# A change to a kernel

A Trainium2 kernel in Tile. Each change is traced through the code before it is run; then its result is given, and at the end why.

## The inputs

From the reference program:

~~~python
D_MODEL = 1024
BATCH = 1
SEQ = 1024
DEPTH = 1
N_HEADS_DIFF = 8
HEAD_DIM_DIFF = 64
V_DIM_DIFF = 2 * HEAD_DIM_DIFF
Q_BLOCK = 128
N_HEADS_GLA = 4
KEY_DIM_GLA = D_MODEL // 2 // N_HEADS_GLA
VAL_DIM_GLA = D_MODEL // N_HEADS_GLA
GLA_RANK = 16
GLA_TAU = 16.0
GLA_CHUNK = 64
N_GROUPS = 4
EXPERTS_PER_GROUP = 8
N_EXPERTS = N_GROUPS * EXPERTS_PER_GROUP
TOP_K_IN_GROUP = 2
D_EXPERT = D_MODEL // 2
MOE_BLOCK = 128
LN_EPS = 1e-5
DEEPNORM_ALPHA = (2.0 * DEPTH) ** 0.25
DEEPNORM_BETA = (8.0 * DEPTH) ** -0.25
W_QA = N_HEADS_DIFF * 2 * HEAD_DIM_DIFF
W_KA = N_HEADS_DIFF * 2 * HEAD_DIM_DIFF
W_VA = N_HEADS_DIFF * V_DIM_DIFF
W_QB = N_HEADS_GLA * KEY_DIM_GLA
W_KB = N_HEADS_GLA * KEY_DIM_GLA
W_VB = N_HEADS_GLA * VAL_DIM_GLA
W_GB = N_HEADS_GLA * VAL_DIM_GLA
W_AB = GLA_RANK
W_GATES = 2 * D_MODEL
IN_WIDTHS = (W_QA, W_KA, W_VA, W_QB, W_KB, W_VB, W_GB, W_AB, W_GATES)
D_IN = W_QA + W_KA + W_VA + W_QB + W_KB + W_VB + W_GB + W_AB + W_GATES
~~~

The reference program's inputs, by name, type and shape:

~~~text
x: float32 [1, 1024, 1024]
c: float32 [1, 1024]
w_ada: float32 [1, 1024, 6144]
b_ada: float32 [1, 6144]
w_in: float32 [1, 1024, 8208]
b_gates: float32 [1, 2048]
w_alpha: float32 [1, 16, 512]
b_alpha: float32 [1, 512]
lambda_q1: float32 [1, 64]
lambda_k1: float32 [1, 64]
lambda_q2: float32 [1, 64]
lambda_k2: float32 [1, 64]
diff_norm_g: float32 [1, 128]
gla_norm_g: float32 [1, 256]
w_branch_a: float32 [1, 1024, 1024]
w_branch_b: float32 [1, 1024, 1024]
w_out: float32 [1, 1024, 1024]
ln1_g: float32 [1, 1024]
ln1_b: float32 [1, 1024]
w_router_g: float32 [1, 1024, 4]
b_router_g: float32 [1, 4]
w_router_e: float32 [1, 1024, 32]
b_router_e: float32 [1, 32]
w_gate_e: float32 [1, 32, 1024, 512]
w_up_e: float32 [1, 32, 1024, 512]
w_down_e: float32 [1, 32, 512, 1024]
ln2_g: float32 [1, 1024]
ln2_b: float32 [1, 1024]
~~~

## The kernel

This version passes the check below. Parts that the changes do not touch are left out, as marked.

~~~python
from contextlib import ExitStack
import numpy as np
import concourse.bass as bass
import concourse.tile as tile
from concourse import mybir
from concourse.masks import make_identity
F32 = mybir.dt.float32
F32R = mybir.dt.float32r
BF = mybir.dt.bfloat16
I32 = mybir.dt.int32
U32 = mybir.dt.uint32
AF = mybir.ActivationFunctionType
ALU = mybir.AluOpType
AX = mybir.AxisListType
PSUM = bass.MemoryType.PSUM
# ... lines 16 to 28 stand in the diff
    return bass.AP(tensor=ap1.tensor, offset=ap1.offset, ap=[[0, n]] + [list(x) for x in ap1.ap])
def rstd(nc, pool, src, mhalf, name):
    st = pool.tile([128, 2, 6], F32, tag="st_bn", name=f"st_{name}")
    for j in range(2):
        nc.vector.bn_stats(st[:, j, :], src[:, j * 512:(j + 1) * 512])
    mv = pool.tile([128, 2], F32, tag="st_mv", name=f"mv_{name}")
    nc.vector.bn_aggr(mv, st)
    nc.vector.tensor_scalar(mv[:, 1:2], mv[:, 1:2], EPS, None, op0=ALU.add)
    rs = pool.tile([128, 1], F32, tag="st_rs", name=f"rs_{name}")
    nc.gpsimd.tensor_tensor(rs, mv[:, 1:2], mhalf, op=ALU.pow)
    return mv[:, 0:1], rs
def standardize(nc, pool, src, dst, mhalf, name, act=False):
# ... lines 41 to 46 left out
    else:
        nc.vector.tensor_scalar(dst, src, mu, rs, op0=ALU.subtract, op1=ALU.mult)
class Moe:
    def __init__(self, tc, ctx, early, cst, wr, br, rows):
# ... lines 51 to 53 left out
        dram = ctx.enter_context(tc.tile_pool(name="moe_dram", bufs=1, space=DRAM))
        self.u2d = dram.tile([1024, 1024], F32, name="u2d")
        self.yd = dram.tile([(NU + NOV) * 128, 1024], F32, name="yd")
        keep = ctx.enter_context(tc.tile_pool(name="moe_keep", bufs=1, reuse_waits="tile"))
        self.keep = keep
        early = early.enter_context(tc.tile_pool(name="moe_early", bufs=1, reuse_waits="tile"))
        self.wts = keep.tile([128, 8, 2], F32, name="wts")
        self.posi = keep.tile([128, 8, 2], I32, name="posi")
        self.idx = keep.tile([128, NU + NOV], I32, name="idx")
# ... lines 63 to 70 left out
        self.idxf = keep.tile([128, NF], F32, name="idxf")
        nc.gpsimd.memset(self.idxf, 0.0)
        self.xw = keep.tile([128, 8, 5], F32, name="xw")
        self.wrs = early.tile([128, 8, 36], F32, name="wrs"); nc.scalar.dma_start(self.wrs, wr)
        self.brs = early.tile([128, 36], F32, name="brs"); nc.scalar.dma_start(self.brs, bcast(br))
        iota = lambda t, pat, base, cm: nc.gpsimd.iota(t, pattern=pat, base=base, channel_multiplier=cm,
                                                       allow_small_or_imprecise_dtypes=True)
        self.ii = keep.tile([128, 128], F32, name="ii"); iota(self.ii, [[1, 128]], 0, 0)
        self.tri = early.tile([128, 128], BF, name="tri")
        nc.gpsimd.memset(self.tri, 1.0)
        nc.gpsimd.affine_select(self.tri, self.tri, pattern=[[1, 128]], base=0, channel_multiplier=-1,
                                compare_op=ALU.is_gt, fill=0.0)
        self.onesb = early.tile([128, 128], BF, name="onesb"); nc.gpsimd.memset(self.onesb, 1.0)
        self.tokid = keep.tile([128, 8], F32, name="tokid"); iota(self.tokid, [[128, 8]], 0, 1)
        self.dg = keep.tile([128, 4], F32, name="dg"); iota(self.dg, [[-1, 4]], 4, 0)
        self.de = keep.tile([128, 32], F32, name="de"); iota(self.de, [[-1, 32]], 32, 0)
        self.th8 = keep.tile([128, 8], F32, name="th8"); iota(self.th8, [[128, 8]], 0, 0)
        self.on32 = keep.tile([128, 32], F32, name="on32"); nc.gpsimd.memset(self.on32, 1.0)
# ... lines 89 to 95 stand in the diff
        for u in range(NOV):
            self.nc.sync.dma_start(self.yd[(NU + u) * 128:(NU + u + 1) * 128, :].rearrange("p (c d) -> p c d", d=256),
                                   zero.unsqueeze(1).to_broadcast([128, 4, 256]))
    def route(self, i0, i1, lgt, pr, pps):
        nc = self.nc
        V = nc.vector
        n = i1 - i0
        w = slice(i0, i1)
        def t(k, nm, dt=F32):
            return pr.tile([128, n, k], dt, tag=f"r_{nm}", name=f"r_{nm}{i0}", bufs=1)
        def each(a, k):
            return a.to_broadcast([128, n, k])
        def firstmax(vals, k, desc, nm, o):
            m, c = t(1, "m" + nm), t(k, "c" + nm)
            V.tensor_reduce(m, vals, axis=AX.X, op=ALU.max)
# ... lines 111 to 115 left out
            f = t(1, "f" + nm)
            V.tensor_reduce(f, c, axis=AX.X, op=ALU.max)
            V.tensor_tensor(o, c, each(f, k), op=ALU.is_equal)
            return m
        L = lgt[:, w]
        go = t(4, "go")
        gm = firstmax(L[:, :, 0:4], 4, self.dg, "g", go)
        V.tensor_scalar(go, go, 1.0, 1e30, op0=ALU.subtract, op1=ALU.mult)
# ... lines 124 to 131 left out
        V.tensor_tensor(A, o1, o2, op=ALU.add)
        pA = pps.tile([128, n + 1, 32], F32, tag="tr", name=f"pA{i0}")
# ... lines 134 to 140 left out
        V.tensor_tensor(self.xw[:, w, 0:4], L[:, :, 0:4], each(gm, 4), op=ALU.subtract)
        V.tensor_tensor(self.xw[:, w, 4:5], m2, m1, op=ALU.subtract)
    def forced(self, i0, i1, pr, pps):
        nc = self.nc
        V = nc.vector
        pf = pps.tile([128, NF], F32, tag="tr", name=f"pf{i0}")
        n = i1 - i0
        tk = pr.tile([128, n, NF], F32, tag="r_tk", name=f"r_tk{i0}")
        V.tensor_tensor(tk, self.o1[:, i0:i1, 0:NF], self.o2[:, i0:i1, 0:NF], op=ALU.add)
        V.tensor_tensor(tk, tk, self.tokid[:, i0:i1].unsqueeze(2).to_broadcast([128, n, NF]), op=ALU.mult)
        for e in range(NF):
# ... lines 152 to 155 left out
        V.tensor_tensor(self.idxf, pf, self.idxf, op=ALU.add)
        if i1 == 8:
            V.tensor_copy(self.idx[:, 0:NF], self.idxf)
    def weights(self, pr):
        nc = self.nc
        V = nc.vector
# ... lines 162 to 164 left out
        V.tensor_reduce(gs, xw[:, :, 0:4], axis=AX.X, op=ALU.add)
        ed = xw[:, :, 4]
        V.scalar_tensor_tensor(gs, ed, 1.0, gs, op0=ALU.add, op1=ALU.mult)
        V.reciprocal(self.wts[:, :, 0], gs)
        V.tensor_tensor(self.wts[:, :, 1], self.wts[:, :, 0], ed, op=ALU.mult)
    def place(self, p1, pr, pps):
        nc = self.nc
        V = nc.vector
        def t(shape, name, dt=F32):
# ... lines 174 to 176 left out
            r = pr.tile([128, n], dt, tag="hL" if n <= 512 else "xL", name=name, bufs=2 if n <= 512 else 3)
# ... lines 178 to 180 left out
        V.scalar_tensor_tensor(key, cnt, 32.0, self.de, op0=ALU.mult, op1=ALU.add)
        ks = key[:, NF:32]
        big = t([128, NS, NS], "bigc")
        V.tensor_tensor(big, ks.unsqueeze(1).to_broadcast([128, NS, NS]), ks.unsqueeze(2).to_broadcast([128, NS, NS]), op=ALU.is_gt)
        er = t([128, NS], "er")
        V.tensor_reduce(er, big, axis=AX.X, op=ALU.add)
        eqc = t([128, NS, NS], "eqc")
        iN = ii[:, 0:NS]
        V.tensor_tensor(eqc, er.unsqueeze(1).to_broadcast([128, NS, NS]),
                        iN.unsqueeze(2).to_broadcast([128, NS, NS]), op=ALU.is_equal)
        V.tensor_tensor(eqc, eqc, iN.unsqueeze(1).to_broadcast([128, NS, NS]), op=ALU.mult)
        eid = t([128, NS], "eid")
        V.tensor_reduce(eid, eqc, axis=AX.X, op=ALU.add)
        V.tensor_scalar(self.eidi[:, NF:32], eid[0:1, :], float(NF), None, op0=ALU.add)
        cap, base = t([128, 32], "cap"), t([128, 32], "base")
        V.memset(cap, 128.0)
# ... lines 197 to 209 stand in the diff
        exm = t([128, 32, 8], "exm")
        V.tensor_tensor(exm, ex.unsqueeze(2).to_broadcast([128, 32, 8]),
                        self.th8.unsqueeze(1).to_broadcast([128, 32, 8]), op=ALU.is_gt)
        nov = t([128, 32], "nov")
        V.tensor_reduce(nov, exm, axis=AX.X, op=ALU.add)
        ovc = t([128, 32], "ovc")
        V.tensor_tensor_scan(ovc, self.on32, nov, 0.0, op0=ALU.mult, op1=ALU.add)
        ob = t([128, 32], "ob")
        V.tensor_tensor(ob, ovc, nov, op=ALU.subtract)
        V.tensor_scalar(ob, ob, 128.0, float(NU * 128), op0=ALU.mult, op1=ALU.add)
        V.tensor_tensor(ob, ob, cap, op=ALU.subtract)
        V.tensor_tensor(ob, ob, base, op=ALU.subtract)
        P_ = t([128, 8, 32], "P_")
        b8 = lambda a: a.unsqueeze(1).to_broadcast([128, 8, 32])
        V.tensor_tensor(P_, self.rank, b8(cap), op=ALU.is_ge)
        V.tensor_tensor(P_, P_, b8(ob), op=ALU.mult)
        V.tensor_tensor(P_, P_, self.rank, op=ALU.add)
        V.tensor_tensor(P_, P_, b8(base), op=ALU.add)
        pos = t([128, 8, 2], "pos")
        pm = t([128, 8, 32], "pm")
        for j, o in enumerate((self.o1, self.o2)):
            V.tensor_tensor(pm, P_, o, op=ALU.mult)
            V.tensor_reduce(pos[:, :, j], pm, axis=AX.X, op=ALU.add)
        V.tensor_copy(self.posi, pos)
        blk, off = t([128, 8, 2], "blk", I32), t([128, 8, 2], "off", I32)
        V.tensor_scalar(blk, self.posi, 7, None, op0=ALU.logical_shift_right)
        V.tensor_scalar(off, self.posi, 127, None, op0=ALU.bitwise_and)
# ... lines 237 to 239 left out
        W = NU + NOV
# ... lines 241 to 245 left out
        ptb = pps.tile([128, W], F32, tag="tr", name="ptb")
        for h in range(2):
            oh = pr.tile([128, 8, 128], F32, tag="xH", name=f"oh{h}", bufs=3)
# ... lines 249 to 252 left out
        V.tensor_copy(self.idx[:, NF:], ptb[:, NF:])
# ... lines 254 to 258 left out
        V.tensor_reduce(ove, ovx, axis=AX.X, op=ALU.add)
        V.tensor_scalar(ove, ove, 31.0, None, op0=ALU.min)
        V.tensor_copy(self.ovei, ove[0:1, :])
    def experts(self, wg, wu, wd, g2d, out, ln2_g, ln2_b, x1d):
        tc, nc = self.tc, self.nc
        V, S = nc.vector, nc.scalar
        ident, mhalf = self.cst["ident"], self.cst["mhalf"]
        idx, yd, u2d = self.idx, self.yd, self.u2d
        MM = nc.tensor.matmul
        wx, wp = ExitStack(), ExitStack()
        wr_ = ExitStack()
        praw = wr_.enter_context(tc.tile_pool(name="raw", bufs=1, reuse_waits="tile"))
        n_raw = 0
        phl = wx.enter_context(tc.tile_pool(name="hl", bufs=3, reuse_waits="tile", side="right"))
        def load(e, which, nm, pool=None, halves=(0, 1), fixed={}):
            src, n = ((wg, 512), (wu, 512), (wd, 1024))[which]
            res = []
            for q in halves:
                nonlocal n_raw
                if q in fixed:
                    raw = fixed[q]
                else:
                    tag, n_raw = "raw" if pool else f"raw{n_raw % NRAW}", n_raw + 1
                    raw = (pool or praw).tile([128, 2048], F32, tag=tag, name=f"raw{nm}_{which}{q}")
                s = src[e:e + 1] if isinstance(e, int) else src[bass.DynSlice(e, 1)]
                nc.sync.dma_start(raw, s[:, q].rearrange("o p n -> p (o n)"))
                res.append((raw, n))
            return res
        def split(half, pool=None):
            raw, n = half
            H = (pool or phl).tile([128, 2048], F32R, tag="wH", name="wH")
            L = (pool or phl).tile([128, 2048], F32R, tag="wL", name="wL")
            for g in range(2):
                s = slice(g * 1024, (g + 1) * 1024)
# ... lines 293 to 304 stand in the diff
        pgu = wp.enter_context(tc.tile_pool(name="pgu", bufs=4, space=PSUM, reuse_waits="tile"))
        py = wp.enter_context(tc.tile_pool(name="py", bufs=2, space=PSUM, reuse_waits="tile"))
        ptr = wp.enter_context(tc.tile_pool(name="ptr", bufs=2, space=PSUM, reuse_waits="tile"))
        g2 = pc.tile([128, 1024], F32, name="g2")
        g2h = pc.tile([128, 512], F32, name="g2h")
        g2q = pc.tile([128, 256], F32, name="g2q")
        def g2_loads():
            nc.gpsimd.dma_start(g2, bcast(g2d))
            for c in range(2):
                nc.gpsimd.dma_start(g2h[c * 64:c * 64 + 64], bcast(g2d[c * 512:c * 512 + 512], 64))
            for c in range(4):
                nc.gpsimd.dma_start(g2q[c * 32:c * 32 + 32], bcast(g2d[c * 256:c * 256 + 256], 32))
        def gather(ixcol, nm):
            xg = px.tile([128, 1024], F32, tag="xg", name=f"xg{nm}")
            self.last_gather = nc.gpsimd.indirect_dma_start(out=xg, out_offset=None, in_=u2d,
                                         in_offset=bass.IndirectOffsetOnAxis(ap=ixcol, axis=0),
                                         bounds_check=1023, oob_is_err=False)
            return xg
        def x_T(xg, nm):
            for h in range(2):
                pt = ptr.tile([128, 4, 128], F32, tag="tr", name=f"tr{nm}_{h}")
                for k in range(4):
                    nc.tensor.transpose(pt[:, k, :], xg[:, (h * 4 + k) * 128:(h * 4 + k + 1) * 128], ident)
                yield slice(h * 4, h * 4 + 4), pt
        def x_hl(u, xg=None):
            if xg is None:
                xg = gather(idx[:, u:u + 1] if isinstance(u, int) else u, f"u{u}" if isinstance(u, int) else "ov")
            H = px.tile([128, 8, 128], F32R, tag="xH", name="xH", bufs=3)
            L = px.tile([128, 8, 128], F32R, tag="xL", name="xL", bufs=3)
            for s, pt in x_T(xg, f"u{u}" if isinstance(u, int) else "ov"):
                S.copy(H[:, s, :], pt)
                V.tensor_tensor(L[:, s, :], pt, H[:, s, :].bitcast(F32), op=ALU.subtract)
            return H, L
        def x_small(u, xg=None):
            if xg is None:
                xg = gather(idx[:, u:u + 1], f"u{u}")
            T = pxs.tile([128, 8, 128], F32, tag="xT", name=f"xT{u}")
# ... lines 342 to 352 stand in the diff
            w = split(half(0, 0), pool)
            yield
            ps = [[None] * n, [None] * n]
            hs = []
            order = ((0, 0), (0, 1), (1, 0), (1, 1), (2, 0))
            for j, (m, q) in enumerate(order[:4]):
                after = split(half(*order[j + 1]), pool)
# ... lines 360 to 395 stand in the diff
            for m_ in range(2):
                p = pgu.tile([128, 512], F32, tag="gu", name="pf")
                for q, (r, n) in enumerate(raws[m_]):
                    for k in range(4):
                        MM(p, T[:, q * 4 + k, :], r[:, k * 512:k * 512 + 512], start=q + k == 0, stop=q + k == 4)
                ps.append(p)
            h = px.tile([128, 512], F32, tag="sg", name="hf", bufs=4)
            S.activation(h, ps[0], AF.Silu)
            V.tensor_tensor(h, ps[1], h, op=ALU.mult)
            pt = ptr.tile([128, 4, 128], F32, tag="tr", name="trf")
            for k in range(4):
                nc.tensor.transpose(pt[:, k, :], h[:, k * 128:(k + 1) * 128], ident)
            hT = px.tile([128, 4, 128], F32, tag="hH", name="hTf")
            S.copy(hT, pt)
            d = raws[2]
            ys = px.tile([128, 1024], F32, tag="ys", name="ysf")
            for c in range(2):
                yp = py.tile([128, 512], F32, tag="y", name="ypf")
                for k in range(4):
                    o = (k % 2) * 1024 + c * 512
                    MM(yp, hT[:, k, :], d[k // 2][0][:, o:o + 512], start=k == 0, stop=k == 3)
                V.tensor_tensor(ys[:, c * 512:c * 512 + 512], yp, g2[:, c * 512:c * 512 + 512], op=ALU.mult)
            nc.gpsimd.dma_start(ydst, ys)
        def small64(r, half, xs, c0, p0):
            T = xs()
            yield
            ps = pgu.tile([128, 512], F32, tag="gu", name=f"ps{r}")
            for k in range(8):
                if k % 4 == 0:
                    a, b = half(0, k // 4)[0], half(1, k // 4)[0]
                x = T[:, k, c0:c0 + 64]
                s = slice((k % 4) * 512, (k % 4) * 512 + 512)
# ... lines 428 to 431 left out
            sg = px.tile([128, 512], F32, tag="sg", name=f"sg{r}", bufs=4)
            S.activation(sg[64:128, :], ps[0:64, :], AF.Silu)
            h = px.tile([64, 512], F32, tag="sg", name=f"h{r}", bufs=4)
            V.tensor_tensor(h, ps[64:128, :], sg[64:128, :], op=ALU.mult)
            pt = ptr.tile([128, 4, 64], F32, tag="tr", name=f"trh{r}")
            for k in range(4):
                nc.tensor.transpose(pt[:, k, :], h[:, k * 128:(k + 1) * 128], ident[0:64, 0:64])
            hT = px.tile([128, 4, 64], F32, tag="hH", name=f"hT{r}")
            V.tensor_copy(hT, pt)
            yield
            d = [half(2, 0), half(2, 1)]
            yp = pgu.tile([128, 512], F32, tag="gu", name=f"yp{r}")
            for k in range(4):
                for c in range(2):
                    o = (k % 2) * 1024 + c * 512
                    MM(yp[c * 64:c * 64 + 64, :], hT[:, k, :], d[k // 2][0][:, o:o + 512], start=k == 0, stop=k == 3)
            ys = px.tile([128, 512], F32, tag="ys", name=f"ys{r}")
            V.tensor_tensor(ys, yp, g2h, op=ALU.mult)
            for c in range(2):
                nc.gpsimd.dma_start(yd[p0:p0 + 64, c * 512:c * 512 + 512], ys[c * 64:c * 64 + 64, :])
            yield
        def small32(r, half, xs, c0, p0, st=nc.gpsimd):
            T = xs()
            yield
            ps = pgu.tile([128, 256], F32, tag="gu", name=f"ps{r}")
            for k in range(8):
                if k % 4 == 0:
                    ab = half(0, k // 4)[0], half(1, k // 4)[0]
                x = T[:, k, c0:c0 + 32]
# ... lines 461 to 465 left out
            sg = px.tile([128, 256], F32, tag="sg", name=f"sg{r}", bufs=4)
            S.activation(sg[64:128, :], ps[0:64, :], AF.Silu)
            h = px.tile([64, 256], F32, tag="sg", name=f"h{r}", bufs=4)
            V.tensor_tensor(h, ps[64:128, :], sg[64:128, :], op=ALU.mult)
            pt = ptr.tile([128, 2, 64], F32, tag="tr", name=f"trh{r}")
            for k in range(2):
                nc.tensor.transpose(pt[:, k, :], h[:, k * 128:(k + 1) * 128], ident[0:64, 0:64])
            hT = px.tile([128, 2, 64], F32, tag="hH", name=f"hT{r}")
            V.tensor_copy(hT, pt)
            yield
            d = [half(2, 0), half(2, 1)]
            yp = pgu.tile([128, 256], F32, tag="gu", name=f"yp{r}")
            for k in range(4):
                hk = hT[:, k % 2, (k // 2) * 32:(k // 2) * 32 + 32]
                for c in range(4):
                    o = (k % 2) * 1024 + c * 256
                    MM(yp[c * 32:c * 32 + 32, :], hk, d[k // 2][0][:, o:o + 256], start=k == 0, stop=k == 3)
            ys = px.tile([128, 256], F32, tag="ys", name=f"ys{r}")
            V.tensor_tensor(ys, yp, g2q, op=ALU.mult)
# ... lines 485 to 506 stand in the diff
            if after:
# ... lines 508 to 527 stand in the diff
                if cur is None:
                    cur = placed(r)
                    next(cur)
                for j in range(steps):
                    if j == steps - 1 and n + 1 < len(rs):
                        ahead = placed(rs[n + 1])
                        next(ahead)
                    next(cur)
# ... lines 536 to 551 stand in the diff
            rows = phl.tile([128, 2, 1024], F32, tag="wH", name="l2")
            for j, src in enumerate((ln2_g, ln2_b)):
                nc.sync.dma_start(rows[:, j], bcast(src))
                l2.append(rows[:, j])
            for i in range(0, 4, 2):
                t = phl.tile([128, 2, 1024], F32, tag="wL", name=f"x1f{i}")
                nc.sync.dma_start(t, x1d[i * 128:(i + 2) * 128, :].rearrange("(c p) d -> p c d", p=128))
                xts[i], xts[i + 1] = t[:, 0], t[:, 1]
        for r in (NS - 3, NS - 2):
            whole_of(placed(r))
        whole_of(placed(NS - 1, last_loads, st=nc.scalar))
        lg, lb = l2
        wr_.close()
        self.weights(pc)
        dg = []
        for j in range(2):
            t = pxs.tile([128, 8, 128], F32, tag="xT", name=f"dg{j}")
            for i in range(8):
                V.tensor_scalar(t[:, i, :], ident, self.wts[:, i, j:j + 1], None, op0=ALU.mult)
            dg.append(t)
# ... lines 572 to 574 left out
        with tc.For_i(0, n_ov, 1) as it:
            e = nc.sync.value_load(self.ovei[0:1, bass.DynSlice(it, 1)], min_val=0, max_val=31)
            ixc = px.tile([128, 1], I32, tag="ixc", name="ixc")
            nc.sync.dma_start(ixc, idx[:, bass.DynSlice(it + NU, 1)])
            whole_of(big(lambda m, q: load(e, m, "ov", prov, halves=(q,))[0], lambda: [x_hl(ixc)],
                [yd.rearrange("(u p) d -> u p d", p=128)[bass.DynSlice(it + NU, 1)].rearrange("o p d -> p (o d)")], st=nc.sync, pool=prov))
# ... lines 581 to 584 left out
        ys = {}
        def y_rows(i):
            ys[i] = []
            for j in range(2):
                y = pf.tile([128, 1024], F32, tag=f"y{j}", name=f"y{j}_{i}", bufs=6)
                nc.gpsimd.indirect_dma_start(out=y, out_offset=None, in_=yd,
                                             in_offset=bass.IndirectOffsetOnAxis(ap=self.posi[:, i, j:j + 1], axis=0),
                                             bounds_check=(NU + NOV) * 128 - 1, oob_is_err=False)
                ys[i].append(y)
        pf2 = fin.enter_context(tc.tile_pool(name="finp", bufs=4, space=PSUM, reuse_waits="tile"))
        order = (4, 5, 6, 7, 0, 1, 2, 3)
        for n, i in enumerate(order):
            for m in order[n:n + 4] if n == 0 else order[n + 3:n + 4]:
                y_rows(m)
            y0, y1 = ys[i]
            ps = pf2.tile([128, 1024], F32, tag="ps", name=f"fs{i}")
            sm = pf.tile([128, 4], F32, tag="sm", name=f"sm{i}")
            terms = [(dg[0][:, i, :], y0), (dg[1][:, i, :], y1)]
            if i > 3:
                terms.insert(0, (ident, xts[i]))
            for k, (w, y) in enumerate(terms):
                for c in range(2):
                    s = slice(c * 512, c * 512 + 512)
                    MM(ps[:, s], w, y[:, s], start=k == 0, stop=y is y1)
# ... lines 609 to 623 left out
def mixer(tc, A, cst, x1d, rowsd, moe, keep):
    nc = tc.nc
    V, S, PE, G = nc.vector, nc.scalar, nc.tensor, nc.gpsimd
    MM = PE.matmul
    ident, mhalf = cst["ident"], cst["mhalf"]
    mctx = ExitStack()
    dram = mctx.enter_context(tc.tile_pool(name="mx_dram", bufs=1, space=DRAM))
# ... lines 631 to 640 left out
    ps_tr = mctx.enter_context(tc.tile_pool(name="ps_tr", bufs=1, space=PSUM, reuse_waits="tile"))
    ps_pv = mctx.enter_context(tc.tile_pool(name="ps_pv", bufs=1, space=PSUM, reuse_waits="tile"))
    pc = mctx.enter_context(tc.tile_pool(name="mxc", bufs=1, reuse_waits="tile"))
    cc = pc.tile([128, 8], F32, name="cc"); S.dma_start(cc, A["c_col"])
    ones = pc.tile([128, 128], F32, name="ones"); V.memset(ones, 1.0)
    onesr = pc.tile([128, 128], F32R, name="onesr"); V.tensor_copy(onesr, ones)
    colb = pc.tile([128, 48], F32, name="colb"); S.dma_start(colb, A["b_ada_col"])
    cond = pc.tile([128, 8], F32, name="cond")
    V.tensor_scalar(cond, cc, -1.0, 85.0, op0=ALU.mult, op1=ALU.min)
    S.activation(cond, cond, AF.Exp)
    V.tensor_scalar(cond, cond, 1.0, None, op0=ALU.add)
    V.reciprocal(cond, cond)
    V.tensor_tensor(cond, cond, cc, op=ALU.mult)
# ... lines 654 to 658 left out
    def split(raw, H, L):
        S.copy(H, raw)
        V.tensor_tensor(L, raw, H.bitcast(F32), op=ALU.subtract)
    wlast = [None]
    def wchunk(src, nm):
        raw = pw.tile([128, 8, 128], F32, tag="wr", name=f"wr_{nm}", bufs=3)
        wlast[0] = nc.sync.dma_start(raw, src)
        H = pw.tile([128, 8, 128], F32R, tag="wH", name=f"wH_{nm}", bufs=2)
        L = pw.tile([128, 8, 128], F32R, tag="wL", name=f"wL_{nm}", bufs=2)
        split(raw, H, L)
        return H, L
    def projT(ps, w, half):
        H, L = w
        s = slice(half * 512, half * 512 + 512)
# ... lines 673 to 676 left out
    st = ExitStack()
    pa = st.enter_context(tc.tile_pool(name="start", bufs=2, reuse_waits="tile"))
    p1 = st.enter_context(tc.tile_pool(name="start1", bufs=1, reuse_waits="tile"))
    xs, was = [], []
    def wa_load(k):
        wa = pa.tile([128, 8, 2, 128], F32, tag="wa", name=f"wa{k}", bufs=3)
        nc.sync.dma_start(wa, A["w_ada_sc"][k])
        was.append(wa)
    def x_load(i):
        xn = p1.tile([128, 1024], F32, tag=f"xn{i}", name=f"xn{i}")
        nc.sync.dma_start(xn, A["x"][i * 128:(i + 1) * 128, :])
        xs.append(xn)
# ... lines 689 to 692 left out
    for i in range(8):
        xlast = standardize(nc, pa, xs[i], xs[i], mhalf, f"x{i}", act=True)
# ... lines 695 to 699 left out
        raw = pw.tile([128, 512], F32, tag="wr", name=f"wvr{c}_{k}", bufs=3)
        wlast[0] = nc.sync.dma_start(raw, A["wv"][c, :, k, :])
        split(raw, wv[c][k][:, 0, :], wv[c][k][:, 1, :])
    def mmv(ps, c, k, i):
        t = slice(i * 128, i * 128 + 128)
# ... lines 705 to 707 left out
    def v_evac(ps, c, i):
        if c >= 2:
            o = pa.tile([128, 512], F32, tag="veH", name=f"ve{c}_{i}")
            S.copy(o, ps)
# ... lines 712 to 714 left out
        H = pa.tile([128, 512], F32R, tag="veH", name=f"veH{c}_{i}")
        L = pa.tile([128, 512], F32R, tag="veL", name=f"veL{c}_{i}")
        split(ps, H, L)
        for T, D in ((H, vdH), (L, vdL)):
            nc.gpsimd.dma_start(D[c * 4:c * 4 + 4, :, i, :].rearrange("h p d -> p h d"),
                              T.rearrange("p (h d) -> p h d", d=128))
# ... lines 721 to 727 left out
    def ada_row(m):
        j, c = divmod(m, 2)
# ... lines 730 to 744 left out
    def u_cols(k):
        pad = ps_pv.tile([128, 2], F32, tag="pv", name=f"pad{k}")
        for m in range(2):
            if k in accs:
                MM(pad[:, m:m + 1], accs[k][:, m, :], ones[:, 0:1], start=True, stop=True)
                continue
# ... lines 751 to 753 left out
        with tc.issue_after(xlast.ins):
# ... lines 755 to 757 left out
        for h in range(2):
            pt = ps_tr.tile([128, 512], F32, tag="tr", name=f"ptx{k}_{h}")
            for i in range(4):
                PE.transpose(pt[:, i * 128:i * 128 + 128], xs[h * 4 + i][:, k * 128:k * 128 + 128], ident)
            s = slice(h * 512, h * 512 + 512)
            S.activation(u32[:, s], pt, AF.Identity, bias=shc[:, 0:1], scale=shc[:, 1:2])
        split(u32, uH[k], uL[k])
    wv_load(0, 0)
    for k in range(9):
        if k < 8:
            if k < 7:
                wa_load(k + 1)
                if k >= KP:
                    with tc.issue_after(xlast.ins):
# ... lines 772 to 777 left out
    gatb = pc.tile([128, 16], F32, name="gatb"); S.dma_start(gatb, A["b_gates_col"])
    albb = pc.tile([128, 4], F32, name="albb"); S.dma_start(albb, A["b_alpha_col"])
    dgc = pc.tile([128, 1], F32, name="dgc"); S.dma_start(dgc, A["diff_g_col"])
    ggc = pc.tile([128, 2], F32, name="ggc"); S.dma_start(ggc, A["gla_g_col"])
# ... lines 782 to 788 left out
    V.tensor_reduce(ls, lpr, axis=AX.X, op=ALU.add)
# ... lines 790 to 792 left out
    V.tensor_scalar(lam, lam, 0.2, None, op0=ALU.add)
    lab = pc.tile([128, 1], F32, name="lab")
    V.tensor_scalar(lab, lam, -1.0, None, op0=ALU.mult)
    V.tensor_tensor(lab, lab, lam, op=ALU.max)
    V.tensor_scalar(lab, lab, 1.0, None, op0=ALU.max)
    V.tensor_scalar(lab.bitcast(U32), lab.bitcast(U32), 0x7F800000, None, op0=ALU.bitwise_and)
# ... lines 799 to 805 left out
    V.tensor_scalar(sthr, sig, FMAX, sig, op0=ALU.mult, op1=ALU.mult)
    seps = pc.tile([128, 1], F32, name="seps")
    V.tensor_scalar(seps, sig, EPS, sig, op0=ALU.mult, op1=ALU.mult)
    V.tensor_scalar(dgc, dgc, 0.8, None, op0=ALU.mult)
# ... lines 810 to 813 left out
        ps = ps_pj.tile([128, 512], F32, tag="pj", name=f"v0_{i}")
# ... lines 815 to 833 left out
    at = ExitStack()
    pb = at.enter_context(tc.tile_pool(name="att", bufs=2, reuse_waits="tile"))
    p1 = at.enter_context(tc.tile_pool(name="att1", bufs=1, reuse_waits="tile"))
    def gates(n):
        w = wchunk(A["wgt"][n], f"g{n}")
        for half in range(2):
# ... lines 840 to 847 left out
        for half in range(2):
# ... lines 849 to 859 left out
        for half in range(2):
# ... lines 861 to 874 left out
        for half in range(2):
# ... lines 876 to 879 left out
        for half in range(2):
# ... lines 881 to 884 left out
    def head(h, B, SQ, SK, kL):
# ... lines 886 to 890 left out
        for P in range(4):
            at_ = []
            for i in (2 * P, 2 * P + 1):
# ... lines 894 to 896 left out
                for c in range(2):
# ... lines 898 to 905 left out
                    nm = pb.tile([128, 1], F32, tag="nm", name=f"nm{h}_{i}{c}", bufs=4)
# ... lines 907 to 916 left out
            nk = 2 * P + 2
            for g in range(P + 1):
                pt = ps_tr.tile([128, 512], F32, tag="tr", name=f"pta{h}_{P}{g}")
                last = g == P
                w = 384 if last else 512
                for kk in range(2):
                    kb = 2 * g + kk
                    for qi in range(2):
                        if last and kk == 1 and qi == 0:
                            continue
                        c0 = 256 if (last and kk == 1) else kk * 256 + qi * 128
# ... lines 928 to 941 left out
        for half in range(2):
# ... lines 943 to 968 left out
    nh = 8
# ... lines 970 to 972 left out
        V.tensor_scalar(B0, B0, 0.5, None, op0=ALU.mult)
# ... lines 974 to 986 left out
    p1 = gl.enter_context(tc.tile_pool(name="gla1", bufs=1, reuse_waits="tile"))
# ... lines 988 to 993 left out
    for half in range(2):
        s = slice(half * 512, half * 512 + 512)
        ps = ps_pj.tile([32, 512], F32, tag="pj", name=f"ab{half}")
# ... lines 997 to 1005 left out
    V.tensor_scalar(si, si, 31, None, op0=ALU.bitwise_and)
# ... lines 1007 to 1010 left out
    V.tensor_scalar(df, df, 0.0, None, op0=ALU.is_ge)
    for hs in lev:
        a_ = p1.tile([128, 32], F32, tag="ma", name=f"ma{hs}")
        b_ = p1.tile([128, 32], F32, tag="mb", name=f"mb{hs}")
        V.tensor_scalar(a_, xf, float(hs), None, op0=ALU.is_ge)
        V.tensor_scalar(b_, xf, float(2 * hs if hs else 1), None, op0=ALU.is_lt)
        V.tensor_tensor(a_, a_, b_, op=ALU.mult)
        V.tensor_tensor(a_, a_, df, op=ALU.mult)
# ... lines 1019 to 1023 left out
        for half in range(2):
# ... lines 1025 to 1038 left out
    def gcore(h, qT, kT, cum, vb):
        def fresh(tag, bufs=1):
# ... lines 1041 to 1046 left out
        for li, hs in enumerate((64, 32) + lev):
# ... lines 1048 to 1064 left out
                p = ps_tr.tile([64, 8, 64], F32, tag="tr", name=f"p64_{h}")
# ... lines 1066 to 1069 left out
                p = ps_tr.tile([128, 8, 32], F32, tag="tr", name=f"p32_{h}")
# ... lines 1071 to 1089 left out
        S.activation(kh, kh, AF.Exp, scale=1.0 / 16)
        V.tensor_tensor(kh, kh, kT, op=ALU.mult)
        S.activation(qh, cum, AF.Exp, scale=1.0 / 16)
        V.tensor_tensor(qh, qh, qT, op=ALU.mult)
# ... lines 1094 to 1096 left out
        for g in range(2):
            pt = ps_tr.tile([128, 4, 128], F32, tag="tr", name=f"ptk{h}_{g}")
# ... lines 1099 to 1103 left out
        st = None
        for c in range(8):
# ... lines 1106 to 1114 left out
            if c < 7:
                pu = ps_tr.tile([128, 256], F32, tag="tr", name=f"pu{h}_{c}")
                MM(pu, khn[:, c, :], vb[:, c, :], start=True, stop=True)
                sn = pg.tile([128, 256], F32, tag="st", name=f"st{h}_{c}")
# ... lines 1119 to 1122 left out
                st = sn
        for half in range(2):
# ... lines 1125 to 1143 left out
        for half in range(2):
# ... lines 1145 to 1162 left out
    p1 = br.enter_context(tc.tile_pool(name="br1", bufs=1, reuse_waits="tile", side="right"))
    pt_ = br.enter_context(tc.tile_pool(name="brt", bufs=2, reuse_waits="tile"))
    pd = br.enter_context(tc.tile_pool(name="br", bufs=1, reuse_waits="tile"))
    po = br.enter_context(tc.tile_pool(name="outp", bufs=2, reuse_waits="tile"))
# ... lines 1167 to 1194 left out
        H, L = wchunk(A[src][n], f"{src}{n}_{half}")
        ps = ps_pj.tile([128, 512], F32, tag="pj", name=f"{src}{n}_{half}")
# ... lines 1197 to 1203 left out
        V.tensor_tensor(g, ps, g, op=ALU.mult)
        return g
    def branches(half, a_, ga, b_, between={}):
# ... lines 1207 to 1214 left out
    rows = {}
# ... lines 1216 to 1218 left out
    def row_loads():
        for n, src in (("g1", rowsd[3]), ("l1g", A["ln1_g"]), ("l1b", A["ln1_b"]), ("sc2", rowsd[1]), ("sh2", rowsd[0])):
            rows[n] = po.tile([128, 1024], F32, name=n, bufs=1)
# ... lines 1222 to 1240 left out
        S.activation(junk, src, AF.Square, bias=nmu, accum_out=sm[:, 0:1])
        V.scalar_tensor_tensor(tmp, src, nmu, g, op0=ALU.add, op1=ALU.mult)
# ... lines 1243 to 1252 left out
        pc4 = ps_tr.tile([128, 4, 36], F32, tag="tr", name="prc")
# ... lines 1254 to 1261 left out
    def out_tile(i):
# ... lines 1263 to 1265 left out
        for h in range(2):
            pool, tag = (ps_pj, "pj") if i > 3 else ((ps_tr, "tr"), (ps_pv, "pv"))[h]
            pt = pool.tile([128, 4, 128], F32, tag=tag, name=f"put{i}_{h}")
# ... lines 1269 to 1305 left out
            H = pw.tile([128, 2, 512], F32R, tag="wH", name=f"woH{c}{k}", bufs=2)
            L = pw.tile([128, 2, 512], F32R, tag="wL", name=f"woL{c}{k}", bufs=2)
# ... lines 1308 to 1332 left out
    ps = {}
# ... lines 1334 to 1377 left out
def whole(tc, A, out):
    nc = tc.nc
    with ExitStack() as ctx:
# ... lines 1381 to 1383 left out
        ident = p.tile([128, 128], F32, name="ident")
# ... lines 1385 to 1390 left out
        early = ExitStack()
# ... lines 1392 to 1395 left out
def kernel(**inputs):
    import concourse.bacc as _bacc
    from concourse.bass_utils import run_bass_kernel_spmd as _run
    ins = layout(inputs)
# ... lines 1400 to 1410 left out
~~~

## The check

Each version is built for the chip and then run in the instruction-level simulator with its race detector on. The run must end, and the outputs must be finite and agree with the reference within bounds. A version can fail by a data race, a semaphore race, a deadlock, NaN or inf, wrong values, a read of memory that it has not written, or a refusal by the build. The simulator fills memory that was never written with NaN and refuses most reads of bytes that still belong to an earlier tile. Tile gives a tile its slot at its first write; tiles of one tag take their slots in the order in which the code first writes them, while other ready work may be reordered; a deadlock over slots is found when the kernel is built.

## Change 1, to the kernel above

~~~diff
--- before.py
+++ after.py
@@ -16,13 +16,17 @@
 DRAM = bass.MemoryType.DRAM
 ALPHA = 2.0 ** 0.25
 EPS = 1e-5
-NF, N256, N128, N64 = 2, 6, 10, 20
+NF, N256, N192, N128, N64 = 1, 4, 6, 8, 19
 NS = 32 - NF
-U256 = NF
-U128 = U256 + 2 * N256
-U64 = U128 + N128 - N256
-U32_ = U64 + (N64 - N128) // 2
-NU = U32_ + -(-(NS - N64) // 4)
+STEPS = ((N256, 64), (N192, 64), (N128, 64), (N64, 32))
+def place_rows(r):
+    base, n = NF * 128 + 256 * r, 256
+    for k, w in STEPS:
+        base -= w * max(r - k, 0)
+        n -= w if r >= k else 0
+    return base, n
+END = place_rows(NS)[0]
+NU = -(-END // 128)
 NOV = 24
 NRAW = 8
 def bcast(ap1, n=128):
@@ -89,7 +93,7 @@
     def zero_rows(self):
         zero = self.o1.rearrange("p a b -> p (a b)")
         self.nc.gpsimd.memset(zero, 0.0)
-        end = U32_ * 128 + 32 * (NS - N64)
+        end = END
         if end < NU * 128:
             self.nc.sync.dma_start(self.yd[end:NU * 128, :].rearrange("p (c d) -> p c d", d=256),
                                    zero[0:NU * 128 - end].unsqueeze(1).to_broadcast([NU * 128 - end, 4, 256]))
@@ -197,13 +201,12 @@
         V.tensor_scalar(base, ii[:, 0:32], 128.0, None, op0=ALU.mult)
         cs, bs = cap[:, NF:32], base[:, NF:32]
         g, d = t([128, NS], "g"), t([128, NS], "d")
-        V.tensor_scalar(cs, er, float(N256), 128.0, op0=ALU.is_lt, op1=ALU.mult)
-        V.tensor_scalar(bs, er, 256.0, float(U256 * 128), op0=ALU.mult, op1=ALU.add)
-        for n, w in ((N256, 128.0), (N128, 64.0), (N64, 32.0)):
+        V.memset(cs, 32.0)
+        V.tensor_scalar(bs, er, 256.0, float(NF * 128), op0=ALU.mult, op1=ALU.add)
+        for n, w in STEPS:
             V.tensor_scalar(d, er, -float(n), 0.0, op0=ALU.add, op1=ALU.max)
-            V.scalar_tensor_tensor(bs, d, -w, bs, op0=ALU.mult, op1=ALU.add)
-        for n, w in ((N128, 64.0), (N64, 32.0), (32.0, 32.0)):
-            V.tensor_scalar(g, er, float(n), w, op0=ALU.is_lt, op1=ALU.mult)
+            V.scalar_tensor_tensor(bs, d, -float(w), bs, op0=ALU.mult, op1=ALU.add)
+            V.tensor_scalar(g, er, float(n), float(w), op0=ALU.is_lt, op1=ALU.mult)
             V.tensor_tensor(cs, cs, g, op=ALU.add)
         ex = t([128, 32], "ex")
         V.tensor_tensor(ex, cnt, cap, op=ALU.subtract)
@@ -293,12 +296,9 @@
                 S.copy(H[:, s], raw[:, s])
                 V.tensor_tensor(L[:, s], raw[:, s], H[:, s].bitcast(F32), op=ALU.subtract)
             return [(H[:, k * n:(k + 1) * n], L[:, k * n:(k + 1) * n]) for k in range(2048 // n)]
-        sp = [phl.tile([128, 2048], F32, tag=t, name=f"rawf0s{j}") for j, t in enumerate(("wL", "wH", "wH"))]
+        sp = [phl.tile([128, 2048], F32, tag=t, name=f"rawf0s{j}") for j, t in enumerate(("wL", "wH"))]
         f0 = [load(0, 0, "f0"), load(0, 1, "f0")]
-        f1 = [load(1, 0, "f1"), load(1, 1, "f1")]
         f0.append(load(0, 2, "f0", fixed={0: sp[1], 1: sp[0]}))
-        f1.append(load(1, 2, "f1", fixed={0: sp[2]}))
-        early = [f0, f1]
         px = wx.enter_context(tc.tile_pool(name="px", bufs=2, reuse_waits="tile", side="right"))
         pxs = wx.enter_context(tc.tile_pool(name="pxs", bufs=2, reuse_waits="tile", side="right"))
         pc = wx.enter_context(tc.tile_pool(name="pxc", bufs=1, reuse_waits="tile", side="right"))
@@ -342,11 +342,25 @@
             for s, pt in x_T(xg, f"u{u}"):
                 V.tensor_copy(T[:, s, :], pt)
             return T
-        def mm3(ps, xh, xl, w, k0, nk, s=slice(0, 512)):
+        def x_pair(u):
+            xg = gather(idx[:, u:u + 1], f"u{u}")
+            T = [px.tile([128, 8, 128], F32R, tag=t, name="x2", bufs=3) for t in ("xH", "xL")]
+            for s, pt in x_T(xg, f"u{u}"):
+                for j in range(2):
+                    p = pt[:, :, j * 64:j * 64 + 64]
+                    S.copy(T[j][:, s, 0:64], p)
+                    V.tensor_tensor(T[j][:, s, 64:128], p, T[j][:, s, 0:64].bitcast(F32), op=ALU.subtract)
+            return T
+        def mm3(ps, x, w, k0, nk, s=slice(0, 512)):
             for k, (wh, wl) in enumerate(w, k0):
-                MM(ps, xh[:, k, :], wh[:, s], start=k == 0, stop=False)
-                MM(ps, xl[:, k, :], wh[:, s], start=False, stop=False)
-                MM(ps, xh[:, k, :], wl[:, s], start=False, stop=k == nk - 1)
+                terms = ((x[0], wh), (x[1], wh), (x[0], wl)) if len(x) == 2 else ((x[0], wh), (x[0], wl))
+                for j, (a, b) in enumerate(terms):
+                    MM(ps, a[:, k, :], b[:, s], start=k + j == 0, stop=k == nk - 1 and b is wl)
+        def halves(ps, nm, tag, bufs):
+            t = px.tile([64, 512], F32, tag=tag, name=nm, bufs=bufs)
+            S.copy(t, ps[64:128])
+            V.tensor_tensor(t, ps[0:64], t, op=ALU.add)
+            return t
         def big(half, xs, ydst, st=nc.gpsimd, pool=None):
             X = xs()
             n = len(X)
@@ -360,36 +374,53 @@
                 for u in range(n):
                     if q == 0:
                         ps[m][u] = pgu.tile([128, 512], F32, tag="gu", name=("pg", "pu")[m])
-                    mm3(ps[m][u], *X[u], w, q * 4, 8)
+                    mm3(ps[m][u], X[u], w, q * 4, 8)
                 w = after
                 if (m, q) == (0, 1):
                     for u in range(n):
-                        sg = px.tile([128, 512], F32, tag="sg", name="sg", bufs=4)
-                        S.activation(sg, ps[0][u], AF.Silu)
+                        if len(X[u]) == 1:
+                            sg = halves(ps[0][u], "sgh", "sg", 4)
+                            S.activation(sg, sg, AF.Silu)
+                        else:
+                            sg = px.tile([128, 512], F32, tag="sg", name="sg", bufs=4)
+                            S.activation(sg, ps[0][u], AF.Silu)
                         hs.append(sg)
                 if j < 3:
                     yield
             w += split(half(2, 1), pool)
             hT = []
             for u in range(n):
-                V.tensor_tensor(hs[u], ps[1][u], hs[u], op=ALU.mult)
-                H = px.tile([128, 4, 128], F32R, tag="hH", name="hH")
-                L = px.tile([128, 4, 128], F32R, tag="hL", name="hL")
-                pt = ptr.tile([128, 4, 128], F32, tag="tr", name="trh")
+                if len(X[u]) == 1:
+                    t = halves(ps[1][u], "uph", "ys", 2)
+                    V.tensor_tensor(hs[u], t, hs[u], op=ALU.mult)
+                    T = px.tile([128, 4, 128], F32R, tag="hH", name="h2")
+                    H, L = T[:, :, 0:64], T[:, :, 64:128]
+                    hT.append((T,))
+                    m = 64
+                else:
+                    V.tensor_tensor(hs[u], ps[1][u], hs[u], op=ALU.mult)
+                    H = px.tile([128, 4, 128], F32R, tag="hH", name="hH")
+                    L = px.tile([128, 4, 128], F32R, tag="hL", name="hL")
+                    hT.append((H, L))
+                    m = 128
+                pt = ptr.tile([128, 4, m], F32, tag="tr", name="trh")
                 for k in range(4):
-                    nc.tensor.transpose(pt[:, k, :], hs[u][:, k * 128:(k + 1) * 128], ident)
+                    nc.tensor.transpose(pt[:, k, :], hs[u][:, k * 128:(k + 1) * 128], ident[0:m, 0:m])
                 S.copy(H, pt)
                 V.tensor_tensor(L, pt, H.bitcast(F32), op=ALU.subtract)
-                hT.append((H, L))
             yield
             for u in range(n):
                 ys = px.tile([128, 1024], F32, tag="ys", name="ys")
                 for c in range(2):
                     s = slice(c * 512, c * 512 + 512)
                     yp = py.tile([128, 512], F32, tag="y", name="yp")
-                    mm3(yp, *hT[u], w, 0, 4, s)
-                    V.tensor_tensor(ys[:, s], yp, g2[:, s], op=ALU.mult)
-                st.dma_start(ydst[u], ys)
+                    mm3(yp, hT[u], w, 0, 4, s)
+                    if len(X[u]) == 1:
+                        t = halves(yp, "yh", "sg", 4)
+                        V.tensor_tensor(ys[0:64, s], t, g2[0:64, s], op=ALU.mult)
+                    else:
+                        V.tensor_tensor(ys[:, s], yp, g2[:, s], op=ALU.mult)
+                st.dma_start(ydst[u], ys if len(X[u]) == 2 else ys[0:64])
             yield
         def full32(raws, T, ydst):
             ps = []
@@ -485,22 +516,16 @@
             for c in range(4):
                 st.dma_start(yd[p0:p0 + 32, c * 256:c * 256 + 256], ys[c * 32:c * 32 + 32, :])
             yield
-        def rows_of(u):
-            return yd[u * 128:(u + 1) * 128, :]
-        xgf = [gather(idx[:, e:e + 1], f"u{e}") for e in range(NF)]
         def whole_of(gen):
             for _ in gen:
                 pass
-        for e in range(NF):
-            if e == 0:
-                T0 = x_small(e, xgf[e])
-                with tc.issue_after(self.last_gather.ins):
-                    g2_loads()
-                full32(early[e], T0, rows_of(e))
-                self.place(pc, px, ptr)
-            else:
-                whole_of(big(lambda m, q: early[e][m][q], lambda: [x_hl(e, xgf[e])], [rows_of(e)]))
-        TS = {}
+        xg0 = gather(idx[:, 0:1], "u0")
+        T0 = x_small(0, xg0)
+        with tc.issue_after(self.last_gather.ins):
+            g2_loads()
+        full32(f0, T0, yd[0:128, :])
+        self.place(pc, px, ptr)
+        TS, TX = {}, {}
         def placed(r, after=None, **kw):
             e = nc.sync.value_load(self.eidi[0:1, NF + r:NF + r + 1], min_val=0, max_val=31)
             half = lambda m, q: load(e, m, f"r{r}", halves=(q,))[0]
@@ -508,20 +533,31 @@
                 got = {(m, q): half(m, q) for m, q in ((0, 0), (1, 0), (0, 1), (1, 1), (2, 0), (2, 1))}
                 half = lambda m, q: got[m, q]
                 after()
-            if r < N128:
-                us = [U256 + 2 * r, U256 + 2 * r + 1] if r < N256 else [U128 + r - N256]
-                return big(half, lambda: [x_hl(u) for u in us], [rows_of(u) for u in us])
-            if r < N64:
-                n, (u, q) = 64, divmod(r - N128, 2)
-                u += U64
-            else:
-                n, (u, q) = 32, divmod(r - N64, 4)
-                u += U32_
-            def rows():
-                if u not in TS:
-                    TS[u] = x_small(u)
-                return TS[u]
-            return (small64 if n == 64 else small32)(r, half, rows, q * n, u * 128 + q * n, **kw)
+            p0, n = place_rows(r)
+            if n <= 64:
+                u, c0 = divmod(p0, 128)
+                def rows():
+                    if u not in TS:
+                        TS[u] = x_small(u)
+                    return TS[u]
+                return (small64 if n == 64 else small32)(r, half, rows, c0, p0, **kw)
+            units = []
+            while n:
+                m = 64 if n == 64 or p0 % 128 else 128
+                units.append((p0, m))
+                p0, n = p0 + m, n - m
+            def xs():
+                res = []
+                for p, m in units:
+                    u = p // 128
+                    if m == 128:
+                        res.append(x_hl(u))
+                        continue
+                    if u not in TX:
+                        TX[u] = x_pair(u)
+                    res.append((TX[u][p % 128 // 64],))
+                return res
+            return big(half, xs, [yd[p:p + m, :] for p, m in units])
         def chain(rs, steps):
             cur = None
             for n, r in enumerate(rs):
@@ -536,16 +572,21 @@
                     yield
                 if n + 1 < len(rs):
                     cur = ahead
-        heavy, light = [], []
-        for n in range(max(N256, N128 - N256)):
-            heavy += [r for r in (n, N256 + n) if r < (N256, N128)[r >= N256]]
+        heavy = list(range(N128))
+        light = []
         for n in range(max(N64 - N128, NS - 3 - N64)):
             light += [r for r in (N128 + n,) if r < N64] + [r for r in (N64 + n,) if r < NS - 3]
-        streams = [chain(heavy, 5), chain(light, 3)]
-        while streams:
-            for g in list(streams):
-                if next(g, streams) is streams:
-                    streams.remove(g)
+        nh, nl = 5 * len(heavy), 3 * len(light)
+        hc, lc = chain(heavy, 5), chain(light, 3)
+        done = 0
+        for j in range(nh):
+            next(hc)
+            while done < nl and done * nh < (j + 1) * nl:
+                next(lc)
+                done += 1
+        for g in (hc, lc):
+            for _ in g:
+                pass
         xts = dict(self.x1)
         l2 = []
         def last_loads():
~~~

### Trace

1. The hunks in order.
 - Constants: NF 2→1, new ladder `STEPS`, `place_rows`, `END`, `NU`.
 - `zero_rows`: the tail of `yd` starts at `END`.
 - `place`: `cap` and `base` are built from `STEPS`.
 - Raw loads: one forced expert; `sp` has two tiles (tags wL, wH), and `f1` is gone.
 - `x_pair`, a new `mm3`, `halves`: tags xH, xL, sg, ys; PSUM tags tr, gu, y.
 - `big`: 64-row units with tags sg, ys, hH and stores of `ys[0:64]`.
 - Driver: only expert 0 is forced, and `TX` is added.
 - `placed`: units come from `place_rows`; the small ranks take `u, c0 = divmod(p0, 128)`.
 - Interleave: `heavy` is 0..7, and light steps are issued in proportion to heavy steps.

2. Layout. NS = 31. `place_rows` gives (128,256) for r=0, (1152,192) for r=4, (1344,192) for r=5, (1536,128) for r=6, (1664,128) for r=7, (1792,64) for r=8, (2432,64) for r=18, (2496,32) for r=19 and (2528,32) for r=20. r=21 starts at 2560 and r=28 at 2816. END = 2880, NU = 23, and the zeroed tail is 64 rows. No gap or overlap appears.

3. `place`. Does the device arithmetic match the host's? `cs` starts at 32. For er=0 it gains 64+64+64+32 = 256; for er=4, 64+64+32+32 = 192; for er=6, 128; for er=8, 64; for er=19, 32. `bs` is `256*er + 128` less `w*max(er-n,0)`, as in `place_rows`. Both agree. `V.memset(cap, 128.0)` leaves the forced expert at 128 rows.

4. Forced expert. `f0` fills raw0 to raw3, then `fixed={0: sp[1], 1: sp[0]}` supplies the down halves. `full32(f0, T0, yd[0:128, :])` reads those three. The removed `f1` has no remaining printed reader.

5. `x_pair` and the 64-row units. r=4 gives units (1152,128) and (1280,64). r=5 gives (1344,64), because 1344 % 128 = 64, then (1408,128). Both 64-row units lie in u=10, as halves 0 and 1, so `TX[10]` is shared by neighbouring ranks. T[j] holds high columns 0..63 and low columns 64..127, each written before `mm3` reads it. Can the xH ring of 3 block? Rank 4 holds the tile for u=9 and the pair tile, and rank 5 adds the tile for u=11, which makes three. Rank 6 needs a fourth, after rank 4's gate and up products free the u=9 tile. Those precede it in program order, since `next(ahead)` comes only at the last of five steps. The ring moves.

6. New `mm3`. With one operand, rows 0..63 get H·wh + H·wl and rows 64..127 get L·wh + L·wl; `halves` adds the two. `start` is true only at k=0, j=0, and `stop` is set on the last `wl`. Each output is 512 fp32 columns, which is one bank. The add reads one PSUM input, `ps[0:64]`, and one SBUF input `t`, both starting at partition 0. The Trainium skill allows VectorE one PSUM tensor input, so this is legal. `S.copy` writes all of `t` first.

7. `big` yields. After `xs` and the first split there is one yield, then three inside the loop, one after hT and one at the end: six, matching one `next` plus five steps. The small generators' counts depend partly on omitted lines (428 to 431, 461 to 465).

8. Interleave. `light` is built from n = 0..10: 8, 19, 9, 20, 10, 21, 11, 22, 12, 23, 13, 24, 14, 25, 15, 26, 16, 27, 17, 18. That is 20 ranks, nl = 60, nh = 40, and `done*nh < (j+1)*nl` ends at 60 of 60.

9. `TS` under that order. The unit u of each light rank is: 8→14, 19→19, 9→14, 20→19, 10→15, 21→20, 11→15, 22→20, 12→16, and so on to 17→18. Rank 18 has p0 = 2432 = 19·128 + 0, so its u is 19. `if u not in TS` finds the entry made by rank 19, so the last light rank reads the tile created second.

10. How many slots does that tile compete for? `T = pxs.tile([128, 8, 128], F32, tag="xT", name=f"xT{u}")` gives no `bufs`, and `pxs` has `bufs=2`. First writes on tag xT run T0, xT14, xT19, xT15, xT20, and so on. T0 ends with `full32`, so xT14 and xT19 fit. xT15 takes the slot of xT14, whose last reader is rank 9, ahead of rank 10.

11. xT20 is first written by rank 21. The two slots then hold xT19 and xT15. A tile is released only after all of its accessors. xT19 still has rank 18 as a reader, the last of the chain. xT15 still has rank 11 as a reader.

12. Could rank 11 run ahead of rank 21 and free xT15? Rank 11's gate and up products write `ps = pgu.tile(..., tag="gu")`. Tiles of one tag are first written in code order, so rank 11's gu tile cannot be first written before rank 21's. Rank 21's is first written by matmuls that read `T[:, k, c0:c0 + 32]` of xT20. The cycle is therefore: xT20 waits for xT15's release; that waits for rank 11's matmuls; those wait for rank 21's gu tile; that waits for xT20. Freeing xT19 instead needs rank 18, whose gu tile comes later still. The raw ring of eight tags adds pressure in the same direction.

13. Does the same order already block before the change? There the 64-row units (two ranks each) and 32-row units (four ranks each) start at separate `U64` and `U32_`. At any point one unit of each class is live, two in all, and a new unit starts only after the previous one of its class has its last reader. The printed old code thus fits two slots. The new layout packs ranks 18, 19 and 20 into u=19, and the order puts rank 18 last, so three units must be live at rank 21.

14. Remaining places. `small32` with c0 = 64 or 96 still reads inside 128 columns. `ys[0:64]` goes to `yd[p:p+64]`, matching shapes. Ranks 28 to 30 use u=22. SBUF: `halves` and `x_pair` reuse existing tags at no larger tile size, and one `sp` request is gone, so the printed code shows no growth.

15. Weighing. The placement arithmetic, the paired units, PSUM use and operand rules close. The one fault is the xT slot cycle at rank 21, which follows from printed slot counts and the fixed first-write order on every schedule. It lies in allocation, so it is met at the build, before any value can be compared. The forecast is a deadlock over the slots of tag xT.

Verdict before the run: it deadlocks (chance of passing: 4 in 100).

### Result

The version deadlocked.

~~~text
DeadlockException: Deadlock detected!
Tile xT20_13662 (needed by I-13668, InstTensorCopy from kernel.py::343) is waiting for a slot of tag 'xT' of pool 'pxs' (bufs=2); all of that tag's slots are held by xT15_13396, xT19_12840.
Tile xgu16_14214 (needed by I-14217, InstDMACopy from kernel.py::319) is waiting for a slot of tag 'xg' of pool 'px' (bufs=2); all of that tag's slots are held by xgu7_14013, xgu8_14033.
Tile rawr11_00_13883 (needed by I-13884, InstDMACopy from kernel.py::287) is waiting for a slot of tag 'raw0' of pool 'raw' (bufs=1); all of that tag's slots are held by rawr21_00_13727.
If the tiles on a line above must be live at the same time, raise bufs= for their tag or give some of them another tag.
  line 1448, in kernel: with tile.TileContext(nc) as tc:
~~~

## Trying a fix

Steps 9 to 13 found it: `xT20` (rank 21) cannot take a `pxs` slot because `xT19` waits for rank 18 and `xT15` for rank 11. The `rawr11_00` and `xgu16` lines follow from it. A repair must bring rank 18 beside ranks 19 and 20; reordering `light` needs no third slot.

~~~diff
--- before.py
+++ after.py
@@ -576,5 +576,5 @@
         light = []
         for n in range(max(N64 - N128, NS - 3 - N64)):
-            light += [r for r in (N128 + n,) if r < N64] + [r for r in (N64 + n,) if r < NS - 3]
+            light += [r for r in (N64 - 1 - n,) if r >= N128] + [r for r in (N64 + n,) if r < NS - 3]
         nh, nl = 5 * len(heavy), 3 * len(light)
         hc, lc = chain(heavy, 5), chain(light, 3)
~~~

The order becomes 18, 19, 17, 20, 16, 21, down to 9, 8. Units 19 and 18 are live first; unit 20 starts after rank 20 ends unit 19, unit 17 after rank 16 ends unit 18, and so on: two live at most. Unit 21 stays for rank 28 while unit 22 replaces unit 14. The light steps still number 60. The risk is a hidden fault in the 64-row units of ranks 4 and 5, their rings or values. Chance of passing: 79 in 100.

The patched version passed the check.

The run confirms that pairing rank 18 with ranks 19 and 20 cures the deadlock for the check (the patched version was not run on a chip). The new ladder and paired units stay; only the order of the 64-row ranks is turned round. "A repair must bring rank 18 beside ranks 19 and 20" is too strong: a third slot, if it fits, would do. The `raw0` wait closes the ring, rather than only following from it.

## Why change 1 failed

The deciding rule is Tile's: a slot returns only after all of the tile's accessors, and the code's `bufs=2` gives tag `xT` two. Tag `raw0` links rank 11 back to rank 21, whose products, in the left-out lines 461 to 465, likely hold that tile. Before the change, `U64` and `U32_` gave the 64-row and 32-row ranks separate units, so `TS[u]` never joined the two classes.

On a chip. The build stops while the instructions are being ordered, so no program exists and nothing reaches a chip.

The trace in hindsight. Steps 9 to 11 decided it and hold. Step 12 closes the ring through the gu order; the message names tag `raw0` instead, which that step mentions only as "pressure", so the gu link is not shown by the run.

Step 2 is false in "2816" for r=28: 2560 + 7·32 = 2784, and 2816 is r=29. Step 14 is false in "Ranks 28 to 30 use u=22": rank 28 uses unit 21; ranks 29 and 30 use 22. Step 3 is false in "gains 64+64+64+32 = 256" for er=0: those four terms make 224, and only with the starting 32 is the sum 256; its conclusion stands. None of these bears on the fault.

Step 7 left the small generators' yields to omitted lines. The patched version supports the closings on pairs, PSUM and placement for the check.

To carry over. When a change alters which work shares a cached tile, or the order in which that work is issued, list the readers of each tile in issue order and count how many tiles are live at once against the tag's `bufs`.
